# A change to a kernel

A Trainium2 kernel in Tile. Each change is traced through the code before it is run; then its result is given, and at the end why.

## The inputs

From the reference program:

~~~python
D_MODEL = 1024
BATCH = 1
SEQ = 2048
DEPTH = 1
D_MIX = 2 * D_MODEL
D_ATT = D_MIX // 2
ATT_HEAD_DIM = 64
ATT_HEADS = D_ATT // ATT_HEAD_DIM
ATT_STEPS = 128
DILATIONS = (1, 4, 16)
D_SSM = D_MIX - D_ATT
SSM_HEAD_DIM = 64
SSM_HEADS = D_SSM // SSM_HEAD_DIM
SSM_GROUPS = 2
SSM_STATE = 128
CONV_WIDTH = 4
CHUNK = 128
D_CONV = D_SSM + 2 * SSM_GROUPS * SSM_STATE
D_IN_PROJ = 4 * D_ATT + D_SSM + D_CONV + SSM_HEADS
SPLITS = (D_ATT, 2 * D_ATT, 3 * D_ATT, 4 * D_ATT, 4 * D_ATT + D_SSM, 4 * D_ATT + D_SSM + D_CONV)
NORM_EPS = 1e-5
kernel_name = 'hybrid_dilated_attn_ssd_block'
_drawn_inputs = setup_inputs
def setup_inputs(seed: int = 0) -> dict:
    key = jax.random.key(seed)
    ks = jax.random.split(key, 14)
    beta = (8.0 * DEPTH) ** -0.25
    f32 = jnp.float32
    x = jax.random.normal(ks[0], (BATCH, SEQ, D_MODEL), f32)
    col_scale = np.ones((D_IN_PROJ,), np.float32)
    col_scale[2 * D_ATT:3 * D_ATT] = beta
    col_scale[4 * D_ATT + D_SSM:4 * D_ATT + 2 * D_SSM] = beta
    w_in = jax.random.normal(ks[1], (DEPTH, D_MODEL, D_IN_PROJ), f32) * (D_MODEL ** -0.5) * jnp.asarray(col_scale)
    conv_w = jax.random.normal(ks[2], (DEPTH, CONV_WIDTH, D_CONV), f32) * (CONV_WIDTH ** -0.5)
    conv_b = 0.02 * jax.random.normal(ks[3], (DEPTH, D_CONV), f32)
    dt0 = jnp.exp(jax.random.uniform(ks[4], (DEPTH, SSM_HEADS), f32, math.log(1e-3), math.log(1e-1)))
    dt_bias = dt0 + jnp.log(-jnp.expm1(-dt0))
    a_log = jnp.log(jax.random.uniform(ks[5], (DEPTH, SSM_HEADS), f32, 1.0, 16.0))
    d_skip = 1.0 + 0.1 * jax.random.normal(ks[6], (DEPTH, SSM_HEADS), f32)
    att_norm_g = 1.0 + 0.1 * jax.random.normal(ks[7], (DEPTH, D_ATT), f32)
    ssm_norm_g = 1.0 + 0.1 * jax.random.normal(ks[8], (DEPTH, D_SSM), f32)
    w_out = jax.random.normal(ks[9], (DEPTH, D_MIX, D_MODEL), f32) * (D_MIX ** -0.5) * beta
    ln_g = 1.0 + 0.1 * jax.random.normal(ks[10], (DEPTH, D_MODEL), f32)
    ln_b = 0.02 * jax.random.normal(ks[11], (DEPTH, D_MODEL), f32)
    return {'x': x, 'w_in': w_in, 'conv_w': conv_w, 'conv_b': conv_b, 'dt_bias': dt_bias,
            'a_log': a_log, 'd_skip': d_skip, 'att_norm_g': att_norm_g, 'ssm_norm_g': ssm_norm_g,
            'w_out': w_out, 'ln_g': ln_g, 'ln_b': ln_b}
def setup_inputs(seed=0):
    import zlib
    import numpy as np
    out = dict(_drawn_inputs(seed))
    spreads = {}
    factors = {'conv_b': 3.806, 'ln_b': 2.849, 'd_skip': 2.683}
    for name, (base, spread) in spreads.items():
        noise = np.random.default_rng([zlib.crc32(name.encode()), seed]).standard_normal(out[name].shape)
        drawn = base * np.exp(spread * noise) if base else spread * noise
        out[name] = __import__('jax').numpy.asarray(drawn.astype(out[name].dtype))
    for name, factor in factors.items():
        out[name] = (out[name] * factor).astype(out[name].dtype)
    return out
~~~

## The kernel

This version passes the check below. Parts that the changes do not touch are left out, as marked.

~~~python
from contextlib import ExitStack
import numpy as np
import concourse.bass as bass
import concourse.tile as tile
from concourse import mybir
from concourse._compat import with_exitstack
F32 = mybir.dt.float32
F32R = mybir.dt.float32r
AF = mybir.ActivationFunctionType
OP = mybir.AluOpType
PSUM = bass.MemoryType.PSUM
DRAM = bass.MemoryType.DRAM
S = 2048
# ... lines 14 to 19 left out
OPTS = dict(schedule_with_timeline_sim=True)
ALPHA = float(np.float32(2.0 ** 0.25))
@with_exitstack
def hybrid_layer(ctx, tc, xb, xc, w52, wv, wdt, convw, convb, dtb, alog, dskp, gcol, wout,
# ... lines 24 to 39 left out
    d_zs = [dtile(f"d_zs{g}", [16, 128, 2, 4, 64]) for g in range(2)]
    d_wv = dtile("d_wv", [2, 7, 128, 2048])
    d_cu = [dtile(f"d_cu{i}", [128, 2, 512]) for i in range(12)]
    d_bc = [dtile(f"d_bc{g}", [128, 16, 2, 128]) for g in range(2)]
    d_cs = dtile("d_cs", [256, 128])
    d_us = [dtile(f"d_us{g}", [16, 128, 4, 128]) for g in range(2)]
    d_wo = dtile("d_wo", [16, 128, 2, D])
    d_ua = dtile("d_ua", [16, 128, 7, 128])
    d_st = [dtile(f"d_st{i}", [3, 4, S]) for i in range(8)]
    d_wd = [dtile(f"d_wd{i}", [3, 2, S]) for i in range(8)]
    ident = consts.tile([128, 128], F32, name="ident")
    one = consts.tile([128, 1], F32, name="one")
    nc.gpsimd.memset(one, 1.0)
    epst = consts.tile([128, 1], F32, name="epst")
    nc.gpsimd.memset(epst, EPS)
    gc = consts.tile([128, 16], F32, name="gc")
    LEFT = ("B11", "T1", "B21", "T2", "B22", "T4", "T3")
    with ExitStack() as c1:
        pp = c1.enter_context(tc.tile_pool(name="pp", bufs=5, space=PSUM))
        ss = c1.enter_context(tc.tile_pool(name="ss", bufs=3, space=PSUM))
        tp = c1.enter_context(tc.tile_pool(name="tp", bufs=1, reuse_waits="tile"))
        T = {}
        def home(nm, x, dt=F32R):
            return tp.tile([128, 4, 512], dt, name=f"T{nm}{x}")
        wp = c1.enter_context(tc.tile_pool(name="wp", bufs=1, reuse_waits="tile"))
        ev = c1.enter_context(tc.tile_pool(name="ev", bufs=6, reuse_waits="tile"))
        late = c1.enter_context(tc.tile_pool(name="late", bufs=1))
        sd, H = None, None
        later, count = {}, [0]
        def after(n, f):
            later.setdefault(count[0] + n, []).append(f)
        def flush():
            while later.get(count[0]):
                later[count[0]].pop(0)()
            count[0] += 1
# ... lines 75 to 92 stand in the diff
            def minus(self, o, a, b, ks, place=None):
                if place and ks[0] == 0:
                    self.r[o] = home(*place, F32)
                for s in self.cut(ks, (o, a, b)):
                    x, y, z = [self.at(n, s) if n == "X" else self.at(n, s) for n in (o, a, b)]
                    if "X" in (o, a, b):
                        x, y, z = [v if n == "X" else v[:, 0] for n, v in ((o, x), (a, y), (b, z))]
                    nc.vector.tensor_tensor(x, y, z, op=OP.subtract)
            def split(self, nm, src, ks):
                if ks[0] == 0:
                    T[nm] = [home(nm, x) for x in "hl"]
                for s in self.cut(ks, (src,)):
                    h, l, r = T[nm][0][:, s], T[nm][1][:, s], self.at(src, s)
                    if src == "X":
                        h, l = h[:, 0], l[:, 0]
                    nc.scalar.copy(h, r)
                    nc.vector.tensor_tensor(l, r, h.bitcast(F32), op=OP.subtract)
            @staticmethod
            def cut(ks, names):
                n = 1 if "X" in names else 2
                return [slice(k, k + min(n, len(ks))) for k in ks[::n]]
            STEPS = {"B11": ("split", "B11", "R11"), "T1r": ("minus", "T1", "X", "R11", ("B22", "l")),
                     "T1": ("split", "T1", "T1"), "T2r": ("minus", "T2", "R22", "T1", ("T4", "l")),
                     "T3r": ("minus", "X", "R22", "X"), "B21": ("split", "B21", "R21"), "B22": ("split", "B22", "R22"),
# ... lines 117 to 123 stand in the diff
                else:
                    getattr(self, f)(*a, ks)
        def column_load(q, ct0, ct1, queue, part=False):
            def load(nm, ct, h):
                q[nm] = wp.tile([128, 4, 128], F32, name="wr", bufs=7)
                queue.dma_start(q[nm], w52[ct][:, 4 * h:4 * h + 4, :])
            def first():
                if not part:
                    q["S1"] = wp.tile([128, 4, 128], F32, name="wr", bufs=7)
                load("A11", ct0, 0)
            steps = [first, lambda: load("A12", ct0, 1), lambda: load("A22", ct1, 1)]
            return steps if part else steps + [lambda: load("A21", ct1, 0)]
        def wide_load(q, s, pool):
            def load(nm, queue, ks=(0, 1, 2, 3)):
                ci, kh = int(nm[1]) - 1, int(nm[2]) - 1
                if ks[0] == 0:
                    q[nm] = pool.tile([128, 4, 256], F32, name=nm) if nm != "A12" else wp.tile([128, 4, 256], F32, name="w4")
                a, b = ks[0], ks[-1] + 1
                queue.dma_start(q[nm][:, a:b].rearrange("p k c -> p (k c)"), wv[s, ci, kh][:, 256 * a:256 * b])
            q["S1"] = pool.tile([128, 4, 256], F32, name="S1")
            return load
        class Slots:
            def __init__(self, wide):
                self.wide, self.t, self.two = wide, {}, {}
            def __getitem__(self, i):
                if i not in self.t:
                    if self.wide:
                        self.t[i] = wp.tile([128, 2, 4, 256], F32R, name="w", bufs=3)
                    elif i == 4:
                        self.t[i] = wp.tile([128, 2, 4, 128], F32R, name="w4")
                    else:
                        j, x = (i // 2, i % 2) if i < 4 else (2, i - 5)
                        if j not in self.two:
                            self.two[j] = wp.tile([128, 2, 2, 4, 128], F32R, name="w", bufs=3)
# ... lines 158 to 170 stand in the diff
                tt("S1", "A21", "A22", OP.add)
                tt("A21", "A11", "A21")
            def third():
                tt("A12", "A12", "A11")
                two(3, "A11")
            return two, [lambda: two(0, "A11"), sums, lambda: two(1, "S1"), lambda: two(2, "A12"),
                         lambda: tt("A11", "S1", "A11"), third,
                         lambda: two(4, "A12"), lambda: two(5, "A22"), lambda: two(6, "A21")]
        def column_reload(W, u, q):
            def step(i):
                t = W[i]
                if i in SUMS:
                    nc.gpsimd.dma_start(t.rearrange("p a k c -> p (a k c)"), d_wc[u, i])
                else:
                    nm = {0: "A11", 2: "A12", 5: "A22"}[i]
                    nc.scalar.copy(t[:, 0], q[nm])
                    nc.gpsimd.tensor_tensor(t[:, 1], q[nm], t[:, 0].bitcast(F32), op=OP.subtract)
            return [lambda i=i: step(i) for i in range(7)]
        def wide_reload(W, s):
            def step(i):
                nc.gpsimd.dma_start(W[i].rearrange("p a k c -> p (a k c)"), d_wv[s, i])
            return [lambda i=i: step(i) for i in range(7)]
        def keep(ps):
            e = ev.tile([128, 512], F32, name="ev")
            nc.scalar.copy(e, ps)
            return e
        def products(W, fin, to=None):
            def mm(ps, i, start=True):
                w, (th, tl) = W[i], T[LEFT[i]]
                for k in range(4):
                    nc.tensor.matmul(ps, w[:, 0, k], th[:, k], start=start and k == 0, stop=False,
                                     skip_group_check=not start)
                    nc.tensor.matmul(ps, w[:, 0, k], tl[:, k], start=False, stop=False,
                                     skip_group_check=not start)
                    nc.tensor.matmul(ps, w[:, 1, k], th[:, k], start=False, stop=(k == 3),
                                     skip_group_check=not start)
            def put(ci, q, a, e, op=OP.add):
                if to:
                    v = lambda x: x.rearrange("p (s j) -> p s j", j=NJ)
                    nc.vector.tensor_tensor(to(ci, q), v(a), v(e), op=op)
                else:
                    nc.vector.tensor_tensor(e, a, e, op=op)
                after(1, lambda: fin(ci, q, e))
            pa, pd, pc, pb = [pp.tile([128, 512], F32, name="pp") for _ in range(4)]
            mm(pa, 0)
            p1 = keep(pa)
            flush()
            mm(pc, 1)
            p5 = keep(pc)
            flush()
            mm(pb, 2)
            put(0, 0, pb, p1)
            flush()
            mm(pa, 3, False)
            u2 = keep(pa)
            flush()
            mm(pc, 4, False)
            put(0, 1, pc, u2)
            flush()
            mm(pd, 5)
            p4 = keep(pd)
            flush()
            mm(pa, 6, False)
# ... lines 234 to 240 stand in the diff
                if ramp and i < 4:
                    order.sort(key=lambda x: x[1])
                for r, k in order:
                    o, t = ps[r // 2][:, 256 * (r % 2):256 * (r % 2) + 256], slice(r * NJ, r * NJ + NJ)
                    for j in range(3):
                        nc.tensor.matmul(o, (th, tl)[j == 1][:, k, t], w[:, int(j == 2), k],
                                         start=start and r % 2 == k == j == 0, stop=(k == 3 and j == 2),
                                         skip_group_check=True)
                return ps
            def put(ci, q, a, e, op=OP.add):
                for b in range(2):
                    nc.vector.tensor_tensor(e[b], a[b], e[b], op=op)
                    after(1, lambda b=b: fin(ci, q, b, e[b]))
            both = lambda ps: [keep(x) for x in ps]
            t = [pp.tile([128, 512], F32, name="pp") for _ in range(4)]
# ... lines 256 to 273 stand in the diff
            pd = [ss.tile([128, 512], F32, name="ss") for _ in range(2)]
            mm(pd, 5)
            p4 = both(pd)
            flush()
            mm(pa, 6, False)
            put(1, 1, pa, p5)
            put(1, 0, pa, p4, OP.subtract)
            flush()
        def fin_v(s, p):
            def f(ci, q, b, e):
                for x in range(2):
                    nc.sync.dma_start(dap(d_v[0], 4 * (8 * p + 4 * q + 2 * b + x) * D + 512 * s + 256 * ci,
                                          [[64 * D, 32], [D, 4], [1, 256]]), e[:, 256 * x:256 * x + 256])
            return f
        def steps_of(p, pool):
# ... lines 289 to 312 stand in the diff
                y = pool.tile([128, 3, 4, 32], F32, name="dt4")
                nc.scalar.copy(y, ps[:, 0:384].rearrange("p (x r c) -> p x r c", x=3, r=4))
                add = lambda o, a, b: nc.vector.tensor_tensor(o, a, b, op=OP.add)
                z = y[:, :, :, 0:16]
                add(z, z, y[:, :, :, 16:32])
                add(z[:, 2], z[:, 2], z[:, 0])
                nc.sync.dma_start(d_dt[:, 8 * p:8 * p + 8].rearrange("p (x r) c -> p x r c", x=2), z[:, 1:3])
            return halves, sums, turn
        def split_w(e, hf, raw, t):
            g = gc[:, e:e + 1]
            nc.scalar.activation(t[:, 0], raw, AF.Copy, scale=g)
            nc.vector.scalar_tensor_tensor(t[:, 1], raw, g, t[:, 0].bitcast(F32), op0=OP.mult, op1=OP.subtract)
            after(2, lambda: nc.gpsimd.dma_start(d_wo[e][:, :, hf * 512:hf * 512 + 512], t.bitcast(F32)))
        def wout_load(pool, j):
            e, hf = j // 2, j % 2
            raw = pool.tile([128, 512], F32, name="woraw", bufs=3)
            nc.scalar.dma_start(raw, wout[e * 128:e * 128 + 128, hf * 512:hf * 512 + 512])
            after(3, lambda: split_w(e, hf, raw, pool.tile([128, 2, 512], F32R, name="wot", bufs=4)))
        def fin_z(p, i):
            def f(ci, q, e):
                nc.scalar.activation(e, e, AF.Silu)
                s = 512 * (2 * p + q)
                nc.sync.dma_start(d_za[i + ci][:, s:s + 512], e)
            return f
        def fin_qk(p, i, to):
            def f(ci, q, e):
                s = 512 * (2 * p + q)
                nc.sync.dma_start(to[i + ci][:, s:s + 512], e)
            return f
        def fin_zs(p, i):
            t = cp.tile([128, 16, 2, 8, 8], F32, name="ez", bufs=1)
            def f(ci, q, e):
                nc.scalar.activation(t[:, :, ci, 4 * q:4 * q + 4].rearrange("p n r j -> p r n j"),
                                     e.rearrange("p (r n j) -> p r n j", r=4, j=8), AF.Silu)
# ... lines 347 to 362 left out
        def conv_fin(i, U):
            def f(ci, q, e):
                nc.vector.tensor_copy(U[ci][:, 1 + q, 1:NJ], U[ci][:, 17 + q, 0:NJ - 1])
                if (ci, q) in ((1, 0), (0, 1)):
                    for n, g in conv_steps(U[ci], i + ci):
                        after(n + (3 if i == 10 else 5) * ci, g)
            return f
        def conv_steps(U, i):
            acc, out = {}, []
            def first(c):
                acc[c] = ss.tile([128, 512], F32, name="ss")
# ... lines 374 to 394 left out
            steps = []
            for c in range(4):
                a = 3 * c // 2
                steps.append((a, lambda c=c: first(c)))
                for j in range(1, 4):
                    steps.append((1 + (3 * c + j - 1) // 2, lambda c=c, j=j: tap(c, j)))
                steps.append((2 + (3 * c + 2) // 2, lambda c=c: last(c)))
            return steps
        def decays(dp):
# ... lines 404 to 442 left out
            pc = ss.tile([128, 512], F32, name="ss")
# ... lines 444 to 447 left out
            nc.vector.tensor_tensor(een, v3(pc[:, 256:496]), cs[:, 0:15], op=OP.subtract)
# ... lines 449 to 451 left out
            pt2 = ss.tile([128, 512], F32, name="ss")
# ... lines 453 to 465 left out
        def ssd_load(n, g):
            A = dict(n=n, g=g)
# ... lines 468 to 476 left out
        def ssd1(A):
            n, g, xs, bc, csb = [A[k] for k in ("n", "g", "xs", "bc", "csb")]
            px = ss.tile([128, 512], F32, name="ss")
# ... lines 480 to 483 left out
            A["pb"] = pb = ss.tile([128, 512], F32, name="ss")
            nc.tensor.transpose(pb[:, 0:128], bc[:, 0, :], ident)
            nc.tensor.matmul(pb[:, 128:256], bc[:, 0, :], bc[:, 1, :], start=True, stop=True)
            if n < 15:
                A["bs"] = bs = [sd.tile([128, 128], F32R, name=f"bs{p}", bufs=b) for p, b in (("h", 2), ("l", 1))]
                nc.scalar.copy(bs[0], pb[:, 0:128])
# ... lines 490 to 495 left out
        def ssd2(A):
# ... lines 497 to 499 left out
            if n < 15:
                nc.vector.tensor_tensor(A["bs"][1], pb[:, 0:128], A["bs"][0].bitcast(F32), op=OP.subtract)
            nc.vector.tensor_tensor(mt, mt, pb[:, 256:384][:, None, :].to_broadcast([128, 8, 128]), op=OP.mult)
            if n < 15:
                A["xds"] = xds = [sd.tile([128, 512], F32R, name=f"xde{p}") for p in "hl"]
                nc.scalar.copy(xds[0], A["xde"])
                nc.gpsimd.tensor_tensor(xds[1], A["xde"], xds[0].bitcast(F32), op=OP.subtract)
# ... lines 507 to 516 left out
        def ssd4(A):
            n, g, xdt, mt, xd = [A[k] for k in ("n", "g", "xdt", "mt", "xd")]
            if n:
                po = ss.tile([128, 512], F32, name="ss")
# ... lines 521 to 527 left out
            pd = ss.tile([128, 512], F32, name="ss")
# ... lines 529 to 537 left out
        def ssd5(A):
            n, g, xd, zt = [A[k] for k in ("n", "g", "xd", "zt")]
            if n < 15:
                bs, xds = A["bs"], A["xds"]
                pst = ss.tile([128, 512], F32, name="ss")
                for i, (a, b) in enumerate(((0, 0), (0, 1), (1, 0))):
# ... lines 544 to 561 left out
        layout = [Slots(x[0] == "v") for _, x in jobs]
        units = [(n, g) for n in range(16) for g in range(2)]
        spots = [7 * 26 + 2 + 4 * i if i < 13 else 7 * 36 + 4 * (i - 13) for i in range(32)]
        SSD, U2, Un, Q = {}, None, None, {}
        def ssd_plan():
# ... lines 567 to 570 left out
            def load(i):
                SSD[i] = ssd_load(*units[i])
            for i, at in enumerate(spots):
                n0 = at - count[0]
                after(max(n0 - 6, 0 if i else 1), lambda i=i: load(i))
                after(n0 - 3, lambda i=i: ssd_decay(SSD[i]))
                for d, f in ((0, ssd1), (1, ssd2), (2, ssd3), (3, ssd4), (4, ssd5)):
                    after(n0 + d, lambda i=i, f=f: f(SSD[i]))
        def keep_wide(s):
            return lambda i, t: nc.sync.dma_start(d_wv[s, i], t.rearrange("p a k c -> p (a k c)").bitcast(F32))
        def keep_sums(u):
            def f(i, t):
                if u is not None and i in SUMS:
                    nc.sync.dma_start(d_wc[u, i], t.rearrange("p a k c -> p (a k c)").bitcast(F32))
            return f
        def ask(m, n, queue):
            if m + n >= len(jobs):
                return
            ph, (kind, i) = jobs[m + n]
            if kind == "v":
                if n == 1 and ph == 1 and i == 1:
                    f = wide_load(Q.setdefault(m + 1, {}), i, vr)
                    for t, nm in ((0, "A11"), (0, "A21"), (1, "A22"), (1, "A12")):
                        after(t, lambda nm=nm: f(nm, queue))
                return
            if n == 1 and m:
                return
            times = ((0, 0, 4, 4), (6, 7, 8, 8))[n - 1] if m == 0 else (5, 6, 7) if m == 35 else (3, 4, 6, 7)
            ct = base[kind] + i
            for t, f in zip(times, column_load(Q.setdefault(m + n, {}), ct, ct + 1, queue, ph == 2)):
                after(t, f)
        def prepare(m):
            ph, (kind, i) = jobs[m + 1]
            wide_now = jobs[m][1][0] == "v"
            W, q = layout[m + 1], Q.setdefault(m + 1, {})
            if kind == "v":
                if ph == 1 and i == 1:
                    two, fs = column_side(W, q, keep_wide(1))
                    times = (4, 4, 5, 6, 6, 7, 8, 9, 10)
                else:
                    fs, times = wide_reload(W, i), (2, 4, 6, 7, 8, 9, 10)
            elif ph == 2:
                fs = column_reload(W, rest.index((kind, i)), q)
# ... lines 614 to 623 stand in the diff
        with tc.manual_schedule(engines={E.PE, E.DVE, E.Activation, E.Pool}):
            tok = Tokens(0, ("T3", "h"))
# ... lines 626 to 653 stand in the diff
            nc.sync.dma_start(tri, cst[:, 128:256])
            cw = late.tile([128, 12, 4], F32, name="cw")
            nc.sync.dma_start(cw, convw)
            cb = late.tile([128, 12], F32, name="cb")
            nc.sync.dma_start(cb, convb)
            dsk = late.tile([128, 8], F32, name="dsk")
            nc.sync.dma_start(dsk, dskp)
            dts = late.tile([128, 16, 16], F32, name="dts")
# ... lines 662 to 680 stand in the diff
            for j in range(32):
                later.setdefault(8 + 27 * j // 16, []).append(lambda j=j: wout_load(wo, j))
            for m, (ph, (kind, i)) in enumerate(jobs):
                p = ph % 2
                if m + 1 < len(jobs):
                    prepare(m)
                    if jobs[m + 1][0] != ph:
                        tok = Tokens(jobs[m + 1][0] % 2)
                        for t, nm in ((0, "R12"), (1, "R11"), (3, "R22"), (5, "R21")):
                            after(t, lambda nm=nm, k=tok: k.load(nm, nc.gpsimd))
                        for t, n in ((3, "B11"), (4, "T1r"), (5, "T1"), (6, "T2r"), (6, "T3r"), (7, "B21"), (7, "B22"),
                                     (8, "T2"), (9, "T4r"), (9, "T4"), (10, "T3")):
                            after(t, lambda n=n, k=tok: k.step(n))
                ask(m, 1, nc.scalar)
                ask(m, 2, nc.scalar)
# ... lines 696 to 708 stand in the diff
                        after(6, lambda i=jobs[m + 1][1][1], U=Un: (U.clear(), conv_tile(i, U)))
                    to = None
                    if kind == "c" and p == 0:
                        fin = fin_u(i)
                    elif kind == "c":
                        U, U2 = U2 or [], None
                        if not U:
                            after(0, lambda i=i, U=U: conv_tile(i, U))
                        after(5, lambda i=i, U=U: conv_tile(i + 1, U))
                        to = lambda ci, q, U=U: U[ci][:, 5 + q:19:4, :]
                        fin = conv_fin(i, U)
                    elif kind == "s":
                        fin = fin_zs(p, i)
                    elif kind == "z":
                        fin = fin_z(p, i)
                    else:
                        fin = fin_qk(p, i, d_q if kind == "q" else d_k)
                    if m == 25:
                        after(5, ssd_plan)
                    U2, Un = Un, None
                    products(layout[m], fin, to)
                if m == 0:
                    sub.close()
                    wo = sub.enter_context(tc.tile_pool(name="wo", bufs=1, side="right", reuse_waits="tile"))
                if m == 10:
                    sub.close()
                    cps.close()
                    vr = sub.enter_context(tc.tile_pool(name="vr2", bufs=1, side="right", reuse_waits="tile"))
                if m == 12:
                    sub.close()
                    cp = cps.enter_context(tc.tile_pool(name="cpb", bufs=1, side="right", reuse_waits="tile"))
            while any(later.values()):
                flush()
    with ExitStack() as c2:
        qk = [c2.enter_context(tc.tile_pool(name=f"qk{i}", bufs=1, side="right", reuse_waits="tile")) for i in range(2)]
# ... lines 744 to 747 left out
        psS = c2.enter_context(tc.tile_pool(name="psS", bufs=4, space=PSUM, reuse_waits="tile"))
        psT = c2.enter_context(tc.tile_pool(name="psT", bufs=2, space=PSUM, reuse_waits="tile"))
# ... lines 750 to 835 left out
        def warm(A):
            ps = psT.tile([128, 512], F32, name="T")
            x = A["k"]
            for n in range(2):
                nc.tensor.matmul(ps, x[:, 0, :], x[:, 4:8, :].rearrange("p r j -> p (r j)"), start=True, stop=True)
        def transposes(d, qd, half, P):
            tp = psT.tile([128, 2, 2, 128], F32, name="T")
# ... lines 843 to 850 left out
            tc_ = psT.tile([128, 2, 2, 128], F32, name="T")
# ... lines 852 to 857 left out
        def values(A, d, qd, half, pts):
# ... lines 859 to 863 left out
            num, v, vs = A["num"][d], A["v"][d], A["vs"].get(d)
            at = lambda bq: 4 * bq + qd if d == 1 else 4 * qd + bq
            out = lambda i, h, lo, hi: A["N"][i][64 * h:64 * h + 64, 128 * half + lo:128 * half + hi]
            def mm(o, l, r, start):
                nc.tensor.matmul(o, l, r, start=start, stop=True, skip_group_check=True)
# ... lines 869 to 887 left out
            if half == 1:
                for i in range(2):
                    nm = A["N"][i][:, 0:256]
                    if d == 0:
                        nc.scalar.copy(f2(num[:, 4 * qd + 2 * i:4 * qd + 2 * i + 2, :]), nm)
                    elif d == 1:
                        o = num.rearrange("p (b s) (n a j) -> p n b a s j", b=4, a=2, j=16)[:, qd, 2 * i:2 * i + 2]
                        nc.scalar.copy(o, nm.rearrange("p (b a s j) -> p b a s j", b=2, a=2, s=4))
                    else:
                        j = 8 * (4 * qd + 2 * i)
                        nc.scalar.copy(num[:, :, j:j + 16].rearrange("p r (n j) -> p n r j", j=4),
                                       nm.rearrange("p (n r j) -> p n r j", r=16, j=4))
        def statistics(A, part):
            pr, st, dst = A["pr"], A["st"], d_st[A["pr"]]
            w = (128, 64)[part]
            ps = psT.tile([128, 512], F32, name="T")
            nc.tensor.transpose(ps[0:w, 0:128], st[:, 128 * part:128 * part + w], ident)
            t = cm_.tile([128, 128], F32, name="sT", bufs=1)
            rows, j = ((slice(64, 128), 16), (slice(0, 64), 4))[part]
            if part == 0:
                nc.scalar.copy(t[0:64], ps[0:64, 0:128])
            nc.scalar.copy(t[rows].rearrange("p (r a j) -> p a r j", a=2, j=j),
                           ps[rows, 0:128].rearrange("p (a r j) -> p a r j", a=2, j=j))
# ... lines 911 to 922 left out
        def weights(A, part):
            m_, s_ = A["cm"][:, :, 0], A["cm"][:, :, 1]
            if part == 0:
# ... lines 926 to 928 left out
                nc.vector.tensor_tensor(m_, mm[:, None, :].to_broadcast([128, 3, 32]), m_, op=OP.subtract)
# ... lines 930 to 969 left out
        ring.update({f"{x}_{i}": (qk[i], 1) for x in "qk" for i in range(2)})
        W, SP, u7, free, os_ = {}, {}, [], [], []
        def big(name, dt=F32R):
            pool, n = ring[name]
            return f2(pool.tile([128, NR, NJ], dt, name=name.split("_")[0], bufs=n))
        def load_w(e, hf, name=None):
            if name:
                W[e] = big(name).rearrange("p (a c) -> p a c", a=2)
            s = slice(0, D) if hf is None else slice(hf * 512, hf * 512 + 512)
            nc.gpsimd.dma_start(W[e][:, :, s], d_wo[e][:, :, s])
# ... lines 980 to 983 left out
        def fetch_raw(n, br, u=None):
            u = raw[n, br] = (row() if u is None else u).rearrange("p (c t) -> p c t", t=128)
# ... lines 986 to 991 left out
        def split(n, br, cs=slice(0, 8), parts=(0, 1)):
# ... lines 993 to 997 left out
            if 0 in parts:
                nc.scalar.copy(part(t, 0)[:, cs], u[:, cs])
            if 1 in parts:
                (nc.gpsimd if (n, br) == (0, 1) else nc.vector).tensor_tensor(
                    part(t, 1)[:, cs], u[:, cs], part(t, 0)[:, cs].bitcast(F32), op=OP.subtract)
        def squares(n, br):
# ... lines 1004 to 1007 left out
            nc.vector.tensor_reduce(sr[n, br], u.rearrange("p c t -> p t c"), axis=mybir.AxisListType.X, op=OP.add)
# ... lines 1009 to 1014 left out
        banks = [("S", psS), ("S", psS), ("S", psS), ("S", psS), ("T", psT), ("T", psT)]
        pns = ["N0", "N1"]
        def product(n, br, hf):
# ... lines 1018 to 1020 left out
            name, pool = banks[0]
            banks.append(banks.pop(0))
            ps = pool.tile([128, 512], F32, name=name)
            for e in range(8):
                wh, wl = W[8 * br + e][:, 0, s], W[8 * br + e][:, 1, s]
                nc.tensor.matmul(ps, uh[:, e, :], wh, start=(e == 0), stop=False)
                nc.tensor.matmul(ps, uh[:, e, :], wl, start=False, stop=False)
                nc.tensor.matmul(ps, ul[:, e, :], wh, start=False, stop=(e == 7))
            if hf:
                free.append(SP.pop((n, br)))
                return ps
# ... lines 1032 to 1037 left out
            return ps
        def add(n, br, hf, ps):
            r, o = small[:, 8 * n + br:8 * n + br + 1], O[n][:, hf * 512:hf * 512 + 512]
            nc.vector.scalar_tensor_tensor(o, ps, r, o, op0=OP.mult, op1=OP.add)
        def norm(n):
# ... lines 1043 to 1052 left out
            if n == 15:
                for s in (slice(0, 512), slice(512, D)):
                    nc.vector.scalar_tensor_tensor(o[:, s], o[:, s], mv[:, 0:1], lg[:, s], op0=OP.subtract,
# ... lines 1056 to 1059 left out
            nc.vector.tensor_scalar(o, o, mv[:, 0:1], sd_, op0=OP.subtract, op1=OP.mult)
# ... lines 1061 to 1065 left out
        STEPS = {(0, 0, 0): (None, "v", 0, 2), (0, 0, 1): (None, "vs", 0, 2), (1, 0, 0): (0, "q", 1),
# ... lines 1067 to 1076 left out
        with tc.manual_schedule(engines={E.PE, E.DVE, E.Activation, E.Pool}):
            for i in range(len(todo) + TA + 1):
# ... lines 1079 to 1100 left out
                if i > TA:
# ... lines 1102 to 1121 left out
                    if at in STEPS:
                        k, x, nx, *dd = STEPS[at]
                        if pr == 7 and k is None and d == 0:
                            x = None
                        if pr and k is not None:
# ... lines 1127 to 1138 left out
                    for e, hf, name in LOADS.get(at, ()):
# ... lines 1140 to 1144 left out
                    if at == (2, 0, 0):
                        zt7 = cm_.tile([128, NR, NJ], F32, name="num", bufs=6)
                        nc.gpsimd.dma_start(f2(zt7), d_za[7])
                        X = big("ex", F32)
                        for j in range(2):
                            fetch_raw(j, 1, X[:, j * D:j * D + D])
# ... lines 1151 to 1153 left out
            os_.append(X)
# ... lines 1155 to 1163 left out
            items = [(4 * j + k, hf) for j in range(2) for k, hf in
                     ((0, 0), (1, 0), (2, 0), (0, 1), (1, 1), (2, 1), (3, 0), (3, 1))]
            items += [(k, hf) for k in range(8, 32) for hf in range(2)]
            splits = {0: 2, 3: 3, 5: 5, 7: 6, 11: 7, 12: 8, 13: 9}
            splits.update({2 * k - 5: k for k in range(10, 32)})
            adds = []
            for i, (k, hf) in enumerate(items):
                n, br = ops[k]
                ps = product(n, br, hf)
                adds.append((n, br, hf, ps))
# ... lines 1174 to 1206 left out
                if i == 4:
                    for e, name in enumerate(("num", "vs", "v", "wb", "num", "wb", "num")):
# ... lines 1209 to 1222 left out
def _tables():
# ... lines 1224 to 1226 left out
    def fill(lo, qpos, kpos, dil):
        steps = qpos - kpos
        ok = (steps >= 0) & (steps <= 128)
        for h in range(16):
            t[h, :, lo:lo + steps.shape[1]] = np.where(ok, np.float32(-8.0) * slopes[h] * (steps * dil).astype(np.float32),
# ... lines 1232 to 1249 left out
def _arrays(x, w_in, conv_w, conv_b, dt_bias, a_log, d_skip, att_norm_g, ssm_norm_g, w_out, ln_g, ln_b):
# ... lines 1251 to 1260 left out
    A["convb"] = conv_b[0].reshape(12, 128).T
    A["dtb"] = np.broadcast_to(dt_bias[0], (128, 16))
    A["alog"] = np.broadcast_to(a_log[0], (128, 16))
    A["dskp"] = np.repeat(d_skip[0].reshape(8, 2).T, 64, axis=0)
    A["gcol"] = np.concatenate([att_norm_g[0], ssm_norm_g[0]]).reshape(16, 128).T
# ... lines 1266 to 1270 left out
    return {n: np.ascontiguousarray(a) for n, a in A.items()}
def kernel(**inputs):
    import concourse.bacc as bacc
    from concourse.bass_utils import run_bass_kernel_spmd
    arrays = _arrays(**{n: np.asarray(a) for n, a in inputs.items()})
    nc = bacc.Bacc("TRN2", target_bir_lowering=False, num_devices=1)
    args = [nc.dram_tensor(n, a.shape, mybir.dt.from_np(a.dtype), kind="ExternalInput").ap()
            for n, a in arrays.items()]
# ... lines 1279 to 1282 left out
    got = r.results[0]["out_0_dram"]
    return np.ascontiguousarray(got.reshape(16, 16, 8, 1024)[:, RR].transpose(0, 2, 1, 3).reshape(1, S, 1024))
~~~

## The check

Each version is built for the chip and then run in the instruction-level simulator with its race detector on. The run must end, and the outputs must be finite and agree with the reference within bounds. A version can fail by a data race, a semaphore race, a deadlock, NaN or inf, wrong values, a read of memory that it has not written, or a refusal by the build. The simulator fills memory that was never written with NaN and refuses most reads of bytes that still belong to an earlier tile. Tile gives a tile its slot at its first write; tiles of one tag take their slots in the order in which the code first writes them, while other ready work may be reordered; a deadlock over slots is found when the kernel is built.

## Change 1, to the kernel above

~~~diff
--- before.py
+++ after.py
@@ -75,18 +75,26 @@
         class Tokens:
             def __init__(self, p, place=("T2", "h")):
                 self.p, self.r = p, {}
-                self.place = {"R11": ("T1", "l"), "R22": place, "R21": ("T4", "h")}
+                self.place = {"R11": ("T1", "l"), "R22": place, "R21": ("T4", "h"), "R12": ("T3", "l")}
+                self.wide = place[0] == "T3"
+                self.steps = dict(self.STEPS)
+                if self.wide:
+                    self.steps.update(T1r=("minus", "T1", "R12", "R11", ("B22", "l")), T3r=("minus", "X", "R22", "R12"))
+                    self.tiles()
+            def tiles(self):
+                self.r["X"] = [wp.tile([128, 512], F32, name="wr", bufs=7) for _ in range(4)]
             BLOCK = {"R11": 0, "R12": 1, "R21": 2, "R22": 3}
             def load(self, nm, queue, ks=(0, 1, 2, 3), n=4):
                 src = xb[self.p, self.BLOCK[nm]]
-                if nm == "R12":
+                few = nm == "R12" and not self.wide
+                if few:
                     n = 1
                     if ks[0] == 0:
-                        self.r["X"] = [wp.tile([128, 512], F32, name="wr", bufs=7) for _ in range(4)]
+                        self.tiles()
                 elif ks[0] == 0:
                     self.r[nm] = home(*self.place[nm], F32)
                 for k in ks[::n]:
-                    t = self.r["X"][k] if nm == "R12" else self.r[nm][:, k:k + n].rearrange("p k t -> p (k t)")
+                    t = self.r["X"][k] if few else self.r[nm][:, k:k + n].rearrange("p k t -> p (k t)")
                     queue.dma_start(t, src[:, 512 * k:512 * (k + n)])
             def at(self, nm, s):
                 return self.r["X"][s.start] if nm == "X" else self.r[nm][:, s]
@@ -117,7 +125,7 @@
                      "T2": ("split", "T2", "T2"), "T4r": ("minus", "T4", "T2", "R21", ("T3", "l")),
                      "T4": ("split", "T4", "T4"), "T3": ("split", "T3", "X")}
             def step(self, n, ks=(0, 1, 2, 3)):
-                f, *a = self.STEPS[n]
+                f, *a = self.steps[n]
                 place = a.pop() if isinstance(a[-1], tuple) else None
                 if place:
                     getattr(self, f)(*a, ks, place)
@@ -158,13 +166,13 @@
                         self.t[i] = self.two[j][:, x]
                 return self.t[i]
         SUMS = (1, 3, 4, 6)
-        def column_side(W, q, save):
+        def column_side(W, q, save, low=nc.gpsimd):
             tt = lambda o, a, b, op=OP.subtract: nc.vector.tensor_tensor(q[o], q[a], q[b], op=op)
             def two(i, nm, ks=(0, 1, 2, 3)):
                 s = slice(ks[0], ks[-1] + 1)
                 h, l, r = W[i][:, 0, s], W[i][:, 1, s], q[nm][:, s]
                 nc.scalar.copy(h, r)
-                nc.gpsimd.tensor_tensor(l, r, h.bitcast(F32), op=OP.subtract)
+                low.tensor_tensor(l, r, h.bitcast(F32), op=OP.subtract)
                 if ks[-1] == 3:
                     save(i, W[i])
             def sums():
@@ -234,7 +242,7 @@
             put(1, 1, pa, p5)
             put(1, 0, pa, p4, OP.subtract)
             flush()
-        def wide_products(W, fin, ramp=False):
+        def wide_products(W, fin, ramp=False, more=lambda nm: None):
             def mm(ps, i, start=True):
                 w, (th, tl) = W[i], T[LEFT[i]]
                 order = [(r, k) for r in range(4) for k in range(4)]
@@ -256,18 +264,22 @@
             pa, pc = t[0::2], t[1::2]
             def first():
                 p5.extend(both(mm(pc, 1)))
+                more("T1")
                 flush()
             def second():
                 put(0, 0, mm([ss.tile([128, 512], F32, name="ss") for _ in range(2)], 2), p1)
+                more("B21")
                 flush()
             p5 = []
             p1 = both(mm(pa, 0))
+            more("B11")
             flush()
             for f in (second, first) if ramp else (first, second):
                 f()
             mm(pa, 3, False)
             u2 = both(pa)
             flush()
+            more("B22")
             mm(pc, 4, False)
             put(0, 1, pc, u2)
             flush()
@@ -289,24 +301,25 @@
             raw = pool.tile([128, 8, 16], F32, name="wd")
             nc.sync.dma_start(raw, wdt)
             wd = pool.tile([128, 8, 32], F32R, name="wdr")
-            got = []
+            got, banks = {}, {0: pp.tile([128, 512], F32, name="pp")}
             def halves():
                 nc.scalar.copy(wd[:, :, 0:16], raw)
                 nc.vector.tensor_tensor(wd[:, :, 16:32], raw, wd[:, :, 0:16].bitcast(F32), op=OP.subtract)
-            def sums():
-                ps = [ss.tile([128, 512], F32, name="ss") for _ in range(2)]
-                e = [ev.tile([128, 512], F32, name="ev") for _ in range(3)]
-                for c, a, nm, x in ((0, 0, "B11", 0), (1, 0, "T1", None), (1, 1, "B22", 2), (0, 1, "B21", 1)):
-                    for k in range(4):
-                        for j, w in ((0, 32), (1, 16)):
-                            nc.tensor.matmul(ps[c][0:w, :], wd[:, k + 4 * a, 0:w], T[nm][j][:, k],
-                                             start=(a == k == j == 0), stop=(k == 3 and j == 1), skip_group_check=True)
-                    if x is not None:
-                        nc.scalar.copy(e[x][0:32], ps[c][0:32])
-                got.extend(e)
+            def sums(nm):
+                c, a, x = {"B11": (0, 0, 0), "T1": (1, 0, None), "B21": (0, 1, 1), "B22": (1, 1, 2)}[nm]
+                if c not in banks:
+                    banks[c] = ss.tile([128, 512], F32, name="ss")
+                ps = banks[c]
+                for k in range(4):
+                    for j, w in ((0, 32), (1, 16)):
+                        nc.tensor.matmul(ps[0:w, :], wd[:, k + 4 * a, 0:w], T[nm][j][:, k],
+                                         start=(a == k == j == 0), stop=(k == 3 and j == 1), skip_group_check=True)
+                if x is not None:
+                    got[x] = ev.tile([128, 512], F32, name="ev")
+                    nc.scalar.copy(got[x][0:32], ps[0:32])
             def turn():
                 ps = ss.tile([128, 512], F32, name="ss")
-                for x, e in enumerate(got):
+                for x, e in got.items():
                     for r in range(4):
                         nc.tensor.transpose(ps[:, 128 * x + 32 * r:128 * x + 32 * r + 32],
                                             e[0:32, r * NJ:r * NJ + NJ], ident[0:32, 0:32])
@@ -614,10 +627,11 @@
                 times = (4, 4, 5, 5, 6, 6, 7) if wide_now else (1, 2, 3, 4, 5, 7, 8)
             else:
                 u = rest.index((kind, i)) if ph == 1 and (kind, i) in rest else None
-                two, fs = column_side(W, q, keep_sums(u))
+                two, fs = column_side(W, q, keep_sums(u), nc.gpsimd if m else nc.vector)
                 times = (4, 5, 5, 6, 6, 7, 7, 8, 9) if wide_now else (1, 2 + (m == 1), 3 + (m == 1), 3, 4, 5, 6, 7, 8)
             for t, f in zip(times, fs):
                 after(t, f)
+        MORE = {0: {n: (n,) for n in ("B11", "T1", "B21", "B22")}, 11: {"T1": ("B11", "T1"), "B21": ("B21",), "B22": ("B22",)}}
         E = mybir.EngineType
         cps, sub = ExitStack(), ExitStack()
         cp = cps.enter_context(tc.tile_pool(name="cpa", bufs=1, side="right", reuse_waits="tile"))
@@ -626,28 +640,27 @@
             Q[0] = {}
             vr = sub.enter_context(tc.tile_pool(name="vr", bufs=1, side="right", reuse_waits="tile"))
             load = wide_load(Q[0], 0, vr)
-            two, wsteps = column_side(layout[0], Q[0], keep_wide(0))
+            two, wsteps = column_side(layout[0], Q[0], keep_wide(0), nc.vector)
             load("A11", nc.sync, (0, 1))
             tok.load("R11", nc.sync, (0,), 1)
             tok.load("R11", nc.sync, (1,), 1)
             load("A11", nc.sync, (2, 3))
-            tok.load("R11", nc.sync, (2,), 1)
-            tok.load("R11", nc.sync, (3,), 1)
+            tok.load("R11", nc.sync, (2, 3), 2)
+            load("A12", nc.scalar)
+            tok.load("R21", nc.sync)
+            load("A21", nc.scalar)
+            load("A22", nc.scalar)
+            dt = steps_of(0, vr)
+            tok.load("R12", nc.sync)
+            tok.load("R22", nc.sync)
             two(0, "A11", (0, 1))
-            load("A12", nc.scalar)
             tok.step("B11", (0,))
-            tok.load("R21", nc.scalar, (0, 1), 2)
             tok.step("B11", (1,))
-            tok.load("R21", nc.scalar, (2, 3), 2)
             two(0, "A11", (2, 3))
-            tok.step("B11", (2,))
-            load("A21", nc.scalar)
-            tok.step("B11", (3,))
-            load("A22", nc.scalar)
-            tok.load("R12", nc.sync)
-            tok.load("R22", nc.sync, n=2)
+            tok.step("B11", (2, 3))
             two(2, "A12")
             tok.step("B21")
+            dt[0]()
             nc.sync.dma_start(ident, cst[:, 0:128])
             nc.sync.dma_start(gc, gcol)
             tri = late.tile([128, 128], F32, name="tri")
@@ -662,19 +675,14 @@
             cs = late.tile([128, 16, 16], F32, name="cs")
             een = late.tile([128, 15, 16], F32, name="een")
             dec = late.tile([128, 15, 16], F32, name="dec")
-            for n in (1, 4, 2):
-                wsteps[n]()
+            wsteps[1]()
+            wsteps[2]()
             tok.step("T1r")
             tok.step("T1")
-            after(0, lambda: tok.step("T2r"))
-            for t, ns in enumerate((("T2",), ("B22", "T3r"), ("T4r", "T4"), ("T3",))):
-                for n in ns:
-                    after(t + 1, lambda n=n: tok.step(n))
-            for t in range(4):
-                after(t, wsteps[5 + t])
-            dt = steps_of(0, vr)
-            for t, f in zip((3, 5, 6), dt):
-                after(t, f)
+            for t, fs in enumerate(((4, 5, "T2r"), ("T2",), ("B22", 6, "T3r"), ("T4r", "T4", 7), ("T3", 8))):
+                for f in fs:
+                    after(t, wsteps[f] if isinstance(f, int) else lambda f=f: tok.step(f))
+            after(6, dt[2])
             for j in range(16):
                 later.setdefault(95 + 4 * j, []).append(lambda j=j: copy_v(0, j))
                 later.setdefault(254 + 5 * j, []).append(lambda j=j: copy_v(1, j))
@@ -696,13 +704,14 @@
                 if kind == "v":
                     if m == 11:
                         dt = steps_of(1, vr)
-                        for t, f in zip((1, 5, 6), dt):
-                            after(t, f)
+                        after(0, dt[0])
+                        after(6, dt[2])
                         dps = decays(vr)
                     if m == 12:
-                        for t in (1, 2, 3, 3, 4, 4, 5, 5, 6):
+                        for t in (0, 1, 2, 2, 3, 3, 4, 5, 6):
                             after(t, lambda: next(dps, None))
-                    wide_products(layout[m], fin_v(i, p), m == 0)
+                    more = lambda nm, m=m, dt=dt: [dt[1](n) for n in MORE.get(m, {}).get(nm, ())]
+                    wide_products(layout[m], fin_v(i, p), m == 0, more)
                 else:
                     if 13 < m + 1 < len(jobs) and jobs[m + 1][1][0] == "c":
                         Un = [None]
~~~

### Trace

1. The diff, in order.
 - `Tokens`: the wide case (`place[0] == "T3"`, only `Tokens(0, ("T3", "h"))`) loads R12 into home T3/l, allocates X up front (4 tiles, tag `wr`, bufs=7), and rewrites T1r and T3r. `step` uses `self.steps`.
 - `column_side`: the low half goes to `low`, which is DVE for job 0 and job 1.
 - `wide_products`: gains `more(nm)` calls.
 - `steps_of`: `sums(nm)` runs in four pieces, with one pp bank, one ss bank and three `ev` tiles.
 - `MORE`: a table for m=0 and m=11.
 - Start: loads and steps are reordered. wsteps 4..8 move to flushes 0,0,2,3,4.
 - m=11: `dt[0]` at 0 and `dt[2]` at 6. m=12: `decays` shifts earlier.

2. Do the homes collide in the wide case? T3/h holds R22, T3/l holds R12, T1/l R11, T4/h R21, B22/l the raw T1, T4/l the raw T2. T4r writes its raw result into T3/l at flush 3. R12's last reader is T3r (`"X", "R22", "R12"`) at flush 2, before it. The B22 split (flush 2) writes B22/l, and T1's last reader T2r is at flush 0. The T4 split reuses R21's and T2's homes after T4r. The T3 split (flush 4) needs T3/h, whose readers B22, T2r and T3r are earlier, and T3/l, whose raw T4 is read by the T4 split at flush 3. Every home is handed over after its last reader.

3. Shapes. T3r contains X, so `cut` gives single slices: `r["X"][k]` is [128,512] and `v[:, 0]` reduces the other two. T1r no longer names X, so it uses two-k slices of [128,2,512] on all three operands. `load("R11", (2, 3), 2)` covers columns 1024:2048 and `step("B11", (2, 3))` gives slice 2:4. Non-wide tokens keep `few` and call `tiles()`. All legal.

4. Does `wr` overflow its 7 slots? At m=0, A11 and A12 come at flush 0, X (4) at flush 2, A22 and A21 at flush 4. The eighth tile waits for X, freed by the T3 split, which was registered for flush 4 before the loop and so is ahead of the loads. S1 is written at flush 5. No cycle.

5. W slots, tag `w`, 3 bufs. First writes: W0, W2, W1, then W3 (flush 0), W4 (2), W5 (3), W6 (4). Each needs, in turn, the product of an earlier index: product 0 precedes flush 0, products 2 and 1 precede flushes 2 and 3, product 3 precedes flush 4. Products 3, 4, 5 and 6 are written after flushes 2, 3, 4 and 5. The data order also holds: wstep 4 (`A11 = S1 - A11`) precedes wstep 5 (`A12 - A11`).

6. `sums` arithmetic and banks at m=0 (ramp order 0, 2, 1). B11 starts bank 0 (pp) and is copied to got[0]; B21 adds and is copied to got[1]. T1 starts bank 1 (ss); B22 adds and is copied to got[2]. That matches the old order per bank, and each start clears only its own bank, as the Trainium skill's PSUM page states for `first_mm`. pp: pa 2, pc 2, bank 0: five of five. ss: product 2 holds two and bank 1 the third; pd later takes the two that put(0,0) freed. B22 is split at flush 2, before `more("B22")` after flush 3. `wd` is written by `dt[0]()` before the loop.

7. `ev` has 6 slots. At m=0: p1 (2), got0, got1, p5 (2): six. u2 takes p1's slots; fin(0,0) was queued for flush 2, before u2. Then got[2] is a seventh: live are got0, got1, p5 (2), u2 (2). It waits on ACT for u2, freed by fin(0,1), whose code stands later. Can that come without ACT? put(0,1) is next on DVE, after work whose ACT copies precede got[2]; its product 4 on PE needs W4 and B22, both issued earlier. The fin DMA is on SP, which `manual_schedule` does not list, so it need not queue behind save(6), which is not ready. It is met.

8. Next p4. p4[0] takes u2's second slot; live are got0..2, p5 (2), p4[0]. p4[1] is again a seventh. Is p5 freed? put(1,1) on DVE stands behind flush 5, where job 1's `two(1)` now has its low half on `nc.vector`, waiting for an ACT copy behind p4[1]. By that route ACT and DVE would wait on each other for ever.

9. Is there another route? `turn` at flush 6 reads got0..2 by PE transposes. PE order is product 5, product 6, transposes. Product 6 needs pa (evacuated by u2), T3 and W6, whose ACT and DVE parts stand at flush 4, ahead of p4 and of flush 5. The transposes need one ss bank: pd holds two, and bank 1 was freed by got[2]'s copy, so one is there. `ident` comes by DMA. Nothing on this path needs DVE's flush 5 or p4[1]. After the transposes got0..2 are released, p4[1] takes a slot, ACT goes on to `two(1)`, and DVE reaches put(1,1). The suspected cycle in step 8 is opened by `for x, e in got.items():`.

10. m=11, order 0, 1, 2. `dt[0]` runs at flush 0, before `more("T1")`. B11 and T1 were split at 3 and 5 of m=10's count, and B21 and B22 at 7, which is flush 0 here. ev: p1, p5, got0, got1 make six; u2 waits for fin(0,0), whose put(0,0) is already on DVE with no later ACT need. got[2] waits on fin(0,1) as in step 7. p4[1] can use p5: flush 5 has no DVE low half, since `nc.gpsimd` is the default there. ss: bank 1 plus product 2's two make three.

11. `decays` in m=12 starts at flush 0, after `turn` in flush 6 of m=11 issued the `d_dt` write. Its inner lines are left out, and moving its first seven steps one flush earlier keeps its steps in order. The `turn` of m=0 uses `vr` before `sub.close()`. DVE low halves are fp32 subtracts from SBUF, legal there.

12. Weighing. No read precedes its write, and no operand breaks a rule. The riskiest spot is the seventh `ev` tile at p4[1] in m=0, opened only by the transposes in `turn`; it rests on a freed slot being given whichever tile frees it first. A pass is the forecast, with a slot deadlock as the remaining risk.

Verdict before the run: it passes the check (chance of passing: 72 in 100).

### Result

The version passed the check. It also gave the right result on a Trainium2 chip.

## Why change 1 passed

A near version read memory that it had not written, or went out of bounds:

~~~text
RuntimeError: Attempt to read data for sbuf tensor wdr_2344 (id: 285) accessed memory that's potentially conflicting with
  - wot_1957 (line 343, id: 240)
~~~

From that version to this one:

~~~diff
--- before.py
+++ after.py
@@ -632,4 +632,5 @@
             for t, f in zip(times, fs):
                 after(t, f)
+        MORE = {0: {n: (n,) for n in ("B11", "T1", "B21", "B22")}, 11: {"T1": ("B11", "T1"), "B21": ("B21",), "B22": ("B22",)}}
         E = mybir.EngineType
         cps, sub = ExitStack(), ExitStack()
@@ -710,5 +711,6 @@
                         for t in (0, 1, 2, 2, 3, 3, 4, 5, 6):
                             after(t, lambda: next(dps, None))
-                    wide_products(layout[m], fin_v(i, p), m == 0, dt[1] if m in (0, 11) else lambda nm: None)
+                    more = lambda nm, m=m, dt=dt: [dt[1](n) for n in MORE.get(m, {}).get(nm, ())]
+                    wide_products(layout[m], fin_v(i, p), m == 0, more)
                 else:
                     if 13 < m + 1 < len(jobs) and jobs[m + 1][1][0] == "c":
~~~

The easiest break is the read of `wd` in job 11. There `after(0, dt[0])` only queues `halves`; it runs in the first `flush()`, and `wide_products` calls `more("B11")` just before that flush. The near version passed `dt[1]` itself for `m in (0, 11)`, so `sums("B11")` multiplied `wd` before any write to it.

The message fits. `wdr` is opened in `vr2` on the right side after `sub.close()` at `m == 10`, and `wot` belonged to the `wo` pool closed there. The reader is likely the matmul on `wd[:, k + 4 * a, 0:w]`; the message names the tensors, not the instruction.

The passing line is `11: {"T1": ("B11", "T1"), ...}`. `MORE` has no "B11" entry for job 11, so its share runs at `more("T1")`, after product 1 and after the first flush, hence after `halves`. B11 still comes first, so `start=(a == k == j == 0)` opens bank 0 before B21 adds to it. Job 0 may keep "B11", because `dt[0]()` is called before the loop.

The rule, that most reads of bytes still belonging to an earlier tile are refused, comes from the check and the message.

The trace in hindsight. Step 10 decided it: "`dt[0]` runs at flush 0, before `more("T1")`", with step 6 covering job 0 by "`wd` is written by `dt[0]()` before the loop". Step 10 did not say that `MORE` drops "B11" in job 11. Step 12 named the seventh `ev` tile as the riskiest spot, while the near version failed on `wd`.

The pass settles that the `ev` waits of steps 7 to 10 do not deadlock in this build; it does not show which slot was freed first. Step 11 rested on the left-out lines of `decays`, and steps 8 and 10 on the job list, which is not printed.

To carry over. When work is split into pieces called between flushes, check for each job that the step writing its operand is issued before the first piece, because `after(0, f)` runs only at the next `flush()`.
